# Transformer trunk: gated delta mixer, block-sparse attention, pooling, squared-ReLU FFN

A Trainium2 kernel in Tile, and a series of changes to it. Each change is traced through the code, then its result is given.

The kernel normalises 512 tokens of 1,024 features, projects them by `w_in`, and runs a gated delta recurrence, compressed and block attention, and pooling over the projections. Most large products are done as in `mm3`, which takes each fp32 operand as a high and a low `F32R` part and accumulates three matmuls in a PSUM bank. `w_out` is applied in three passes that add into `x2`, after which `x2_norm` and `x2_T` scale and transpose `x2` into `h2h` and `h2l` for a squared-ReLU FFN in eight slices. Generators interleave the stages in program order, PSUM tiles are drawn from eight one-slot tags `b0` to `b7`, and the pools on the left and right sides of SBUF are opened and closed per stage. Tile orders the engines by tile accesses and slot releases.

## The inputs

The reference program's inputs, by name, type and shape:

~~~text
x: float32 [1, 512, 1024]
norm_mix: float32 [1, 1024]
w_in: float32 [1, 1024, 2974]
conv_w: float32 [1, 4, 1152]
a_log: float32 [1, 6]
dt_bias: float32 [1, 6]
gdn_norm: float32 [1, 64]
nsa_q_norm: float32 [1, 64]
nsa_k_norm: float32 [1, 3, 64]
cmp_pos: float32 [1, 2, 32, 64]
cmp_w1: float32 [1, 2, 2048, 256]
cmp_w2: float32 [1, 2, 256, 64]
pool_w: float32 [1, 4, 64, 64]
pool_scale: float32 [1, 256]
w_out: float32 [1, 1024, 1024]
norm_ffn: float32 [1, 1024]
w_ffn1: float32 [1, 1024, 4096]
w_ffn2: float32 [1, 4096, 1024]
~~~

## The kernel

This version passes the check below. Parts that the changes do not touch are left out, as marked.

~~~python
from contextlib import ExitStack
import concourse.bass as bass
import concourse.tile as tile
from concourse import mybir
from concourse.bass import ts
from concourse.masks import make_identity
from concourse._compat import with_exitstack
F32 = mybir.dt.float32
F32R = mybir.dt.float32r
BF16 = mybir.dt.bfloat16
F16 = mybir.dt.float16
U16 = mybir.dt.uint16
I32 = mybir.dt.int32
AF = mybir.ActivationFunctionType
ALU = mybir.AluOpType
AX = mybir.AxisListType
PSUM = bass.MemoryType.PSUM
P = 128
T = 512
D = 1024
NT = T // P
KC = D // P
DFF = 4096
H = 6
HD = 64
NEG = -1e30
EPS = 1e-6
def f32v(ap):
    return ap.bitcast(F32)
@with_exitstack
def trunk_kernel(ctx, tc, x, norm_mix, w_in, conv_w, a_log, dt_bias, gdn_norm, nsa_q_norm, nsa_k_norm,
                 cmp_pos, cmp_w1, cmp_w2, pool_w, pool_scale, w_out, norm_ffn, w_ffn1, w_ffn2, out):
    nc = tc.nc
    V, S, G, PE, SY = nc.vector, nc.scalar, nc.gpsimd, nc.tensor, nc.sync
    def pool(name, bufs, side="left", space=None, reuse="tile"):
        kw = {} if space is None else {"space": space}
        return tc.tile_pool(name=name, bufs=bufs, side=side, reuse_waits=reuse, **kw)
    cst = ctx.enter_context(pool("cst", 1))
    sml = ctx.enter_context(pool("sml", 2))
    bank = ctx.enter_context(pool("bank", 1, space=PSUM))
    _n = [0]
    def nm(s):
        _n[0] += 1
        return f"{s}{_n[0]}"
    def banks(*ids):
        c = [0]
        def get():
            b_ = ids[c[0] % len(ids)]
            c[0] += 1
            return bank.tile([P, 512], F32, tag=f"b{b_}", name=nm("ps"))
        return get
    pm, pg, pn = banks(0, 1, 2), banks(4, 5), banks(7)
    pga, pgb = banks(4), banks(5)
    go = banks(3)
    pp_, ps_, pc_ = banks(3, 6), banks(3), banks(6)
    def ctile(shape, dt, name):
        return cst.tile(shape, dt, tag=name, name=name)
    r2 = ctx.enter_context(pool("r2", 1))
    N2 = 25
    def t2(shape, name, dt=F32):
        return r2.tile(shape, dt, tag="t", name=nm(name), bufs=N2)
    rgt0 = ExitStack()
    hTp = rgt0.enter_context(pool("hT", 1, side="right"))
    wsp = rgt0.enter_context(pool("wsp", 2, side="right"))
    xes = ExitStack()
    xin = xes.enter_context(pool("xin", 1, side="right"))
    ident = ctile([P, P], F32, "ident")
    make_identity(nc, ident)
    identb = ctile([P, P], BF16, "identb")
    rcp = ctile([P, 16], F32, "rcp")
    G.iota(rcp, [[1, 16]], base=1, channel_multiplier=0, allow_small_or_imprecise_dtypes=True)
    V.reciprocal(rcp, rcp)
    def bc(ap, name, n, tmp=True):
        t = xin.tile([P, n], F32, tag=name, name=name) if tmp else ctile([P, n], F32, name)
        SY.dma_start(t, ap.partition_broadcast(P))
        return t
    def rsqrt(y, a, n, p=P):
        V.tensor_single_scalar(y.bitcast(I32), a.bitcast(I32), 1, ALU.logical_shift_right)
        V.tensor_scalar(y.bitcast(I32), y.bitcast(I32), -1.0, float(0x5EF759DF - 0x80000000), ALU.mult, ALU.add)
        t = sml.tile([P, n], F32, tag=f"rs{n}", name=nm("rs"))[:p]
        for _ in range(3):
            if n == 1:
                V.scalar_tensor_tensor(t, y, a, y, ALU.mult, ALU.mult)
            else:
                V.tensor_tensor(t, y, y, ALU.mult)
                V.tensor_tensor(t, t, a, ALU.mult)
            V.scalar_tensor_tensor(y, t, -1.5, y, ALU.add, ALU.mult)
    late = []
    def load(parts, pl_=None, tag="", bufs=(1, 1, 4)):
# ... lines 90 to 92 left out
        hi, lo = (pl_.tile([P, nk, n], F32R, tag=t_ + tag, name=nm(t_), bufs=bufs[1]) for t_ in ("hi", "lo"))
        rs = []
        for k in range(0, nk, bufs[2]):
            r = pl_.tile([P, bufs[2], n], F32, tag="raw" + tag, name=nm("raw"), bufs=bufs[0])
# ... lines 97 to 100 left out
        return rs, hi, lo
    def split(rs, hi, lo, e="AG"):
        for r, k in rs:
            {"A": S.copy, "V": V.tensor_copy, "G": G.tensor_copy}[e[0]](hi[:, k], r)
            {"V": V, "G": G}[e[1]].tensor_tensor(lo[:, k], r, f32v(hi[:, k]), ALU.subtract)
        return hi, lo
    def load_half(parts, tag="", bufs=(2, 2, 2), e="AG"):
        return split(*load(parts, tag=tag, bufs=bufs), e)
    def mm3(ps, ah, al, bh, bl, start, stop, **kw):
        PE.matmul(ps, ah, bh, start=start, stop=False, **kw)
        PE.matmul(ps, ah, bl, start=False, stop=False, **kw)
        PE.matmul(ps, al, bh, start=False, stop=stop, **kw)
    def split_rows(dst_h, dst_l, ps):
        S.copy(dst_h, ps)
        V.tensor_tensor(dst_l, ps, f32v(dst_h), ALU.subtract)
    kp = tc.keep_in_program_order
    def norm_sq(i):
        ss = sml.tile([P, 1], F32, tag="ss0", name=nm("ss"))
        sq = xin.tile([P, D], F32, tag="sq", name=nm("sq"))
        kp(S.activation(sq, xw[i], AF.Square, accum_out=ss))
        nr[i] = ss
    def norm_root(i):
        ss = nr[i]
        r, t = (sml.tile([P, 1], F32, tag=t_, name=nm(t_)) for t_ in ("r1", "rs1"))
# ... lines 125 to 135 left out
    def norm_b(i):
        scr = [t2([P, T], "scr") for _ in range(2)]
        for b in range(2):
            kp(V.scalar_tensor_tensor(scr[b], xt[i][b], nr[i][0], gmix[b], ALU.mult, ALU.mult))
        nps[i] = [pg() for _ in range(2)]
        for ps, sc in zip(nps[i], scr):
            for k in range(4):
                t_ = kp(PE.transpose(ps[:, ts(k, P)], sc[:, ts(k, P)], ident))
        return t_
    def norm_c(i):
        for q, ps in enumerate(nps[i]):
            c = slice(4 * q, 4 * q + 4), ts(i, P)
            p3 = ps.rearrange("p (k t) -> p k t", k=4)
            a_ = kp(S.copy(hTh[:, c[0], c[1]], p3))
            v_ = kp(V.tensor_tensor(hTl[:, c[0], c[1]], p3, f32v(hTh[:, c[0], c[1]]), ALU.subtract))
        return a_, v_
    hTh = hTp.tile([P, KC, T], F32R, tag="hTh", name="hTh")
    hTl = hTp.tile([P, KC, T], F32R, tag="hTl", name="hTl")
    win = w_in[0]
    slab_a = ([], [])
    def load_x(i):
        t = xin.tile([P, D], F32, tag=f"x{i}", name=f"x{i}")
        SY.dma_start(t, x[0, ts(i, P), :])
        xw[i] = t
        xt[i] = [t[:, ts(b, T)] for b in range(2)]
    def dma_a(q):
        rows = slice(512 * q, 512 * q + 512)
        return load([(0, win[rows, 1536:1804]), (268, win[rows, 2700:2718])], xin, f"a{q}")
    def hi_a(q):
        rs, hi, lo = ra[q]
        for r, k in rs:
            kp(S.copy(hi[:, k], r))
    def lo_a(q):
        rs, hi, lo = ra[q]
        for r, k in rs:
            kp(V.tensor_tensor(lo[:, k], r, f32v(hi[:, k]), ALU.subtract))
        for k in range(4):
            for c, t_ in enumerate((hi, lo)):
                slab_a[c].append(t_[:, k])
    xt, xw, ra, nr, nps = {}, {}, [], {}, {}
    one1 = xin.tile([1, 1], F32, tag="one1", name="one1")
    V.memset(one1, 1.0)
    S.activation(one1, one1, AF.Square)
    load_x(0)
    grow = xin.tile([1, D], F32, tag="grow", name="grow")
    S.dma_start(grow, norm_mix[0:1, :])
    onep = xin.tile([1, P], F32, tag="onep", name="onep")
    V.memset(onep, 1.0)
    wps = pn()
    gmix = [pp_() for _ in range(2)]
    for n_ in (8, None, 8):
        if n_:
            for _ in range(n_):
                kp(PE.matmul(wps[:, 0:P], ident, ident, start=True, stop=True))
        else:
            for b in range(2):
                kp(PE.matmul(gmix[b], onep, grow[:, ts(b, T)], start=True, stop=True))
    for i in range(2):
        ra.append(dma_a(i))
        load_x(i + 1)
    load_x(3)
    BA = ctile([P, NT, 12], F32, "BA")
    gate = ctile([P, NT, 18], F32, "gate")
    aps = {}
    def proj_a(i, k0, k1):
        if k0 == 0:
            aps[i] = pm()
        ps = aps[i][:, :286]
        for k in range(k0, k1):
            ah, al = hTh[:, k, ts(i, P)], hTl[:, k, ts(i, P)]
            kp(PE.matmul(ps, ah, slab_a[0][k], start=k == 0, stop=False))
            kp(PE.matmul(ps, ah, slab_a[1][k], start=False, stop=False))
            kp(PE.matmul(ps, al, slab_a[0][k], start=False, stop=k == KC - 1))
    def block_mask(name, cond_pattern):
        t = ctile([P, P], F32, name)
        G.memset(t, 1.0)
        step, base, mult = cond_pattern
        G.affine_select(t, t, [[step, P]], ALU.is_ge, 0.0, base=base, channel_multiplier=mult)
        G.memset(t[0:64, 64:128], 0.0)
        G.memset(t[64:128, 0:64], 0.0)
        return t
    G.tensor_copy(identb, ident)
    sgt = block_mask("sgt", (-1, -1, 1))
    sle = block_mask("sle", (1, 0, -1))
    id2 = ctile([P, 64], F32, "id2")
    le64 = ctile([P, 64], F32, "le64")
    lvf = xin.tile([P, 7, 64], F32, tag="lvf", name="lvf")
    lv = ctile([P, 7, 64], U16, "lv")
    id16 = ctile([P, 64], F16, "id16")
    for p in range(2):
        h = slice(64 * p, 64 * p + 64)
        G.tensor_copy(id2[h], ident[h, h])
        G.tensor_copy(le64[h], sle[h, h])
    G.tensor_copy(id16, id2)
    blk1 = ctile([P, P], F32, "blk1")
    G.memset(blk1, 0.0)
    for p in range(2):
        G.memset(blk1[64 * p:64 * p + 64, 64 * p:64 * p + 64], 1.0)
    negf = xin.tile([P, P], F32, tag="negf", name="negf")
    G.memset(negf, 0.0)
    G.affine_select(negf, negf, [[-1, P]], ALU.is_ge, NEG, base=0, channel_multiplier=1)
    lt64 = ctile([P, 64], F32, "lt64")
    nm64 = ctile([P, 64], BF16, "nm64")
# ... lines 239 to 242 left out
    ngc = xin.tile([P, NT, 32], F32, tag="ngc", name="ngc")
    G.memset(ngc, 0.0)
    G.affine_select(ngc, ngc, [[P, NT], [-16, 32]], ALU.is_ge, NEG, base=-31, channel_multiplier=1)
    ngcb3 = ctile([P, 3 * NT * 32], BF16, "ngcb3")
    for a in range(3):
        G.tensor_copy(ngcb3[:, ts(a, NT * 32)], ngc.rearrange("p a b -> p (a b)"))
    vld = ctile([P, 1], F32, "vld")
    G.memset(vld, 1.0)
# ... lines 251 to 280 left out
    vrow = xin.tile([78, P], F32, tag="vrow", name="vrow")
# ... lines 282 to 285 left out
    SY.dma_start(vrow[70:78, :], norm_ffn[0].rearrange("(k p) -> k p", p=P))
    ps = pn()
    PE.transpose(ps[:, :78], vrow, ident[:78, :78])
    vT = ctile([P, 78], F32, "vT")
    V.tensor_copy(vT, ps[:, :78])
    cwT = ctile([P, 36], F32, "cwT")
    V.tensor_scalar(cwT, vT[:, 0:36], 0.5, None, ALU.mult)
    qn_b = bc(nsa_q_norm[0], "qn_b", HD)
    kn_b = bc(nsa_k_norm[0].rearrange("a d -> (a d)"), "kn_b", 3 * HD)
    gn_b = bc(gdn_norm[0], "gn_b", HD)
    al_b = bc(a_log[0], "al_b", H, False)
    dt_b = bc(dt_bias[0], "dt_b", H, False)
    gk_b = ctile([P, 3, HD], F32, "gk_b")
    V.tensor_tensor(gk_b, kn_b.rearrange("p (a d) -> p a d", a=3), qn_b.unsqueeze(1).to_broadcast([P, 3, HD]),
                    ALU.mult)
    gnh = ctile([P, HD], F32, "gnh")
    V.tensor_scalar(gnh, gn_b, 0.5, None, ALU.mult)
    for m in range(6):
        n = 1 << m
        G.memset(lvf[:, m], 0.0)
        for p in range(2):
            h = slice(64 * p, 64 * p + 64)
            v = lvf[h, m].rearrange("p (b t) -> p b t", t=2 * n)[:, :, 0:n]
            G.memset(v, 1.0)
            G.affine_select(v, v, [[-2 * n, 32 // n], [0, n]], ALU.is_ge, 0.0, base=-n, channel_multiplier=1)
            G.affine_select(v, v, [[2 * n, 32 // n], [0, n]], ALU.is_ge, 0.0, base=2 * n - 1, channel_multiplier=-1)
    G.memset(lvf[:, 6], 0.0)
    for p in range(2):
        h = slice(64 * p, 64 * p + 64)
        v = lvf[h, 6].rearrange("p (b t) -> p b t", t=2)[:, :, 1:2]
        G.memset(v, 1.0)
        G.affine_select(v, v, [[-2, 32], [0, 1]], ALU.is_ge, 0.0, base=0, channel_multiplier=1)
        G.affine_select(v, v, [[2, 32], [0, 1]], ALU.is_ge, 0.0, base=0, channel_multiplier=-1)
    G.tensor_copy(lv, lvf)
    consts.close()
    yTh, yTl = [None] * KC, [None] * KC
    def y_tiles(cs):
        for c in cs:
            yTh[c], yTl[c] = t2([P, T], f"yTh{c}", F32R), t2([P, T], f"yTl{c}", F32R)
    gd = ExitStack()
    gdp = gd.enter_context(pool("gd", 1))
    halves = [slice(0, 64), slice(64, 128)]
    XT, Vt = {}, {}
    VC = ctile([96, 2, HD], F32, "VC")
    KCT = ctile([P, 2, 64], F32R, "KCT")
    kr = gdp.tile([P, NT, H, HD], F32, tag="kr", name="kr")
    qr = gdp.tile([P, NT, H, HD], F32, tag="qr", name="qr")
    vb = gdp.tile([P, NT, H, HD], F32, tag="vb", name="vb")
    zt = gdp.tile([P, NT, H, HD], F32, tag="zt", name="zt")
    def heads(ap, n):
        return ap.rearrange("p (h d) -> p h d", h=n)
    for i in range(NT):
        ps = aps[i]
        S.copy(BA[:, i, :], ps[:, 0:12])
        S.copy(zt[:, i, 0:4], heads(ps[:, 12:268], 4))
        S.activation(gate[:, i, :], ps[:, 268:286], AF.Tanh, scale=0.5)
    gate1 = V.tensor_scalar(gate, gate, 0.5, 0.5, ALU.mult, ALU.add)
    xes.close()
    cmp_ = rgt0.enter_context(pool("cmp", 1, side="right"))
    nsl = [0]
    def chunks(parts):
        for q in range(2):
            nsl[0] += 1
            hi, lo = load_half([(c0, v[4 * P * q:4 * P * q + 4 * P]) for c0, v in parts], e="AV")
            yield [(4 * q + k, hi[:, k], lo[:, k]) for k in range(4)]
    def proj_tok(parts, done):
        pss = [pm() for _ in range(2)]
        for ws in chunks(parts):
            for b, ps in enumerate(pss):
                for k, wh, wl in ws:
                    for i in range(2):
                        for n_, (a_, w_) in enumerate(((hTh, wh), (hTh, wl), (hTl, wh))):
                            PE.matmul(ps[:, ts(i, 256)], a_[:, k, ts(2 * b + i, P)], w_,
                                      start=(k == 0 and n_ == 0 and i == 0),
                                      stop=(k == KC - 1 and n_ == 2 and i == 1), skip_group_check=True)
                    yield 0.64
        done([ps.rearrange("p (i n) -> p i n", i=2) for ps in pss])
    def proj_feat(cols, done):
        pss = [pm() for _ in cols]
        for ws in chunks([(P * f, win[:, c:c + P]) for f, c in enumerate(cols)]
                         if len(cols) == 1 or cols[1] != cols[0] + P else [(0, win[:, cols[0]:cols[0] + 2 * P])]):
            for f, ps in enumerate(pss):
                for k, wh, wl in ws:
                    mm3(ps, wh[:, ts(f, P)], wl[:, ts(f, P)], hTh[:, k], hTl[:, k], k == 0, k == KC - 1)
                    yield 0.64
        yield from done(pss)
    Fs = {}
    def windows(pss):
        for a, ps in enumerate(pss):
            for kv in range(2):
                F = t2([P, 528], f"F{a}{kv}")
                G.memset(F[:, 504:528], 0.0)
                src = ps[64 * kv:64 * kv + 64]
                S.copy(F[0:64, 0:512], src)
                S.copy(F[64:128, 0:511], src[:, 1:512])
                Fs[a, kv] = F
        yield 0
# ... lines 383 to 431 left out
    def unit_norm(kind):
        ss, dst = (ssk, kr) if kind == "k" else (ssq, qr)
        V.tensor_scalar(ss, ss, 0.5, 0.5 * EPS, ALU.mult, ALU.add)
        rs = ctile([P, NT, H], F32, f"rs{kind}")
        rsqrt(rs.rearrange("p i h -> p (i h)"), ss.rearrange("p i h -> p (i h)"), 24)
        if kind == "k":
            V.tensor_tensor(rs, rs, sbt, ALU.mult)
        else:
            V.tensor_scalar(rs, rs, 0.125, None, ALU.mult)
        for i in range(NT):
            V.tensor_tensor(dst[:, i], dst[:, i], rs[:, i].unsqueeze(2).to_broadcast([P, H, HD]), ALU.mult)
    def prep_heads(src, kg, qn, dst):
        n = len(dst)
        X = [t2([P, 4, P], "X") for _ in range(NT)]
        for b in range(2):
            scr = t2([P, 2, 4, HD], "qks")
            s_ = scr[:, :, 0:n]
            ss = sml.tile([P, 2, n], F32, tag=f"ssp{n}", name=nm("ss"))
            r = sml.tile([P, 2, n], F32, tag=f"rp{n}", name=nm("r"))
# ... lines 451 to 494 left out
    def compress_half(a, q):
# ... lines 496 to 508 left out
        w2 = cmp_.tile([P, 2, HD], F32, tag="w2", name=nm("w2"))
        S.dma_start(w2, cmp_w2[0, a].rearrange("(m p) d -> p m d", p=P))
        hid = cmp_.tile([P, 256], F32, tag="hid", name=nm("hid"))
# ... lines 512 to 515 left out
        hh = cmp_.tile([P, 128], F32, tag="hh", name=nm("hh"))
        ht = cmp_.tile([P, 128], F32, tag="ht", name=nm("ht"))
# ... lines 518 to 520 left out
        if a == 0:
# ... lines 522 to 524 left out
            kcs = cmp_.tile([64, HD], F32, tag="kcs", name=nm("kcs"))
            ss = sml.tile([P, 1], F32, tag="ss1", name=nm("ss"))
            r = sml.tile([P, 1], F32, tag="r1", name=nm("r"))
# ... lines 528 to 531 left out
            kx = cmp_.tile([64, 2, P], F32, tag="hid", name=nm("kx"))
            S.copy(kx[:, 0, 0:HD].bitcast(F32R), kcs)
            S.copy(kx[:, 0, HD:P].bitcast(F32R), kcs)
            V.tensor_tensor(kx[:, 1, 0:HD], kcs, kx[:, 0, 0:HD], ALU.subtract)
            V.tensor_tensor(kx[:, 1, HD:P], kcs, kx[:, 0, 0:HD], ALU.subtract)
            kq = acc[:, 0:128]
            for b in range(2):
                PE.transpose(kq[:, ts(b, 64)], kx[:, b, :], ident[:64, :64])
            S.copy(KCT.rearrange("p k (b n) -> p b k n", b=2), kq[:, 0:128].rearrange("p (b k n) -> p b k n", b=2, k=2))
        else:
            vp = acc[:, 384:512]
            for rep in range(3):
                for kv in range(2):
                    for m in range(2):
                        PE.matmul(vp[32 * rep:32 * rep + 32, ts(kv, HD)], hh[:, 64 * m + 32 * kv:64 * m + 32 * kv + 32],
                                  w2[:, m, :], start=(m == 0), stop=(m == 1))
            S.copy(VC, vp[0:96, 0:128].rearrange("p (k d) -> p k d", k=2))
    PW = ctile([P, 2, P], F32, "PW")
# ... lines 550 to 553 left out
    def pooling(f, ps):
        A = t2([P, 528], "pA")
        M = t2([P, T], "pM")
        G.memset(A[:, 0:16], 0.0)
        S.copy(A[:, 16:528], ps)
        cur, lo, sums = A, 0, {}
        for w in ((2, 4) if f == 0 else (2, 4, 8, 16)):
            nx = t2([P, 528], "pw")
            d = w // 2
            lo += d
            V.tensor_tensor(nx[:, lo:528], cur[:, lo:528], cur[:, lo - d:528 - d], ALU.add)
            sums[w] = cur = nx
        for a in range(2):
# ... lines 567 to 577 left out
        V.scalar_tensor_tensor(yTl[6 + f], pp, sc, f32v(yTh[6 + f]), ALU.mult, ALU.subtract)
    def gate_z(c0, ps, src):
        for b in range(2):
            n = src[b].shape[-1]
            t = t2([P, 2, 256], "zs")[:, :, :n]
            S.activation(t, src[b], AF.Tanh, scale=0.5)
            zo = zt[:, 2 * b:2 * b + 2].rearrange("p i h d -> p i (h d)")[:, :, c0:c0 + n]
            V.scalar_tensor_tensor(zo, t, 1.0, src[b], ALU.add, ALU.mult)
            for i in range(2 * b, 2 * b + 2):
                z3 = zt[:, i, c0 // HD:(c0 + n) // HD, :]
                G.tensor_tensor(z3, z3, gnh.unsqueeze(1).to_broadcast([P, n // HD, HD]), ALU.mult)
    def vcopy(b0, pss):
        for b in range(2):
            if b not in Vt:
                Vt[b] = t2([P, 2, 4, HD], "Vt")
            S.copy(Vt[b][:, :, b0:b0 + 2, :], pss[b][:, :, 0:128].rearrange("p i (k d) -> p i k d", k=2))
    def conv_slab(cols):
        fs = {"q": 0, "k": 384, "v": 768, "u": 2718}
        def done(pss):
            for (kind, j), ps in zip(cols, pss):
                if kind == "u":
                    pooling(j, ps)
                else:
                    conv(kind, j, ps)
                    if kind != "v" and j == 2:
                        unit_norm(kind)
                yield 0.5
        yield from proj_feat([fs[k] + P * j for k, j in cols], done)
    gs = gd.enter_context(pool("gs", 1))
    gte = ExitStack()
    gt = gte.enter_context(pool("gt", 1))
    GB = dict(kT=2, D1=2, LT=4, QK=4, qdT=4, tmp=3, gls=2, vn=2, S=3, L16=4)
    for a in range(2):
        GB.update({f"X{a}": 1, f"IX{a}": 1, f"TT1{a}": 1, f"T{a}": 4, f"R{a}": 2})
    def bch(r):
        return r.unsqueeze(2).to_broadcast([P, H, HD])
    def bs(m):
        return m.unsqueeze(1).to_broadcast([P, 6, 64])
    def w1t(shape, name, tag=None, dt=F32):
        tag = tag or name
        pl_ = gs if tag in ("LT", "QK", "qdT", "gls", "vn", "S", "tmp") else gt
        return pl_.tile(shape, dt, tag=tag, name=nm(name), bufs=GB[tag])
    def hcol(s_):
        return 2 * (s_ % 3) + s_ // 3
    def v6(ps):
        return ps[:, 0:384].rearrange("p (s c) -> p s c", s=6)
    def head_T(src):
        ps = pp_()
        for j in range(3):
            PE.transpose(ps[:, ts(j, P)], src[:, 2 * j:2 * j + 2, :].rearrange("p a d -> p (a d)"), ident)
        return ps[:, 0:384].rearrange("p (j a t) -> p j a t", j=3, a=2)
    def decayed(dst, kT, qT, dec):
        for hp in range(2):
            kk = pp_()
            for j in range(3):
                for p in range(2):
                    PE.matmul(kk[halves[p], ts(j, 64)], kT[halves[hp], j, p], qT[halves[hp], j, p], start=True, stop=True)
            yield 0.3
            ss = slice(3 * hp, 3 * hp + 3)
            V.tensor_tensor(dst[:, ss], kk[:, 0:192].rearrange("p (s c) -> p s c", s=3), dec[:, ss], ALU.mult)
# ... lines 638 to 659 left out
    def gdn_prep_q(i):
# ... lines 661 to 678 left out
        have.add(("q", i))
    def sysmm(pb, lhsT, rhs):
        ps = pb()
        for s_ in range(6):
            for p in range(2):
                PE.matmul(ps[halves[p], ts(s_, 64)], lhsT(halves[p], s_), rhs(halves[p], s_), start=True, stop=True)
        return v6(ps)
    def at(t):
        return lambda h, s_: t[h, s_]
    WI = [[gt.tile([P, 6, 64], F16, tag=f"W{a}{m}", name=f"W{a}{m}") for m in range(7)] for a in range(2)]
    with tc.issue_after(gate1.ins):
        for ws in zip(*WI):
            for w_ in ws:
                V.tensor_copy(w_, bs(id16))
    def gdn_solve(i):
        d = grp[i]
        LT = d["LT"]
        ln = i % 2
        pb = (pga, pgb)[ln]
        def tl(name, tag, dt=F32):
            return w1t([P, 6, 64], name, f"{tag}{ln}", dt)
        T16, TT16 = WI[ln][0], WI[ln][6]
        V.copy_predicated(TT16, bs(lv[:, 6]), d["L16"])
        for m in range(6):
            W = WI[ln][m]
            yp = sysmm(pb, at(d["L16"]), (lambda h, s_: id16[h]) if m == 0 else at(T16))
            V.copy_predicated(W, bs(lv[:, m]), yp)
            yield 0.33
            if m:
                nt = tl("T16", "T", F16)
                S.copy(nt, sysmm(pb, at(TT16), at(W)))
                yield 0.33
                tt = tl("TT16", "T", F16)
                S.copy(tt, sysmm(pb, at(W), at(TT16)))
                T16, TT16 = nt, tt
                yield 0.33
        X, IX = tl("X", "X"), tl("IX", "IX")
        def residual():
            V.tensor_tensor(IX, bs(id2), X, ALU.subtract)
            r = tl("R", "R", F16)
            V.tensor_tensor(r, IX, sysmm(pb, lambda h, s_: LT[h, s_], at(X)), ALU.subtract)
            return r
        G.tensor_copy(X, T16)
        r = residual()
        yield 0.8
        V.tensor_tensor(X, sysmm(pb, at(TT16), at(r)), X, ALU.add)
        yield 0.33
        TT1 = tl("TT1", "TT1")
        V.tensor_tensor(TT1, sysmm(pb, at(r), at(TT16)), TT16, ALU.add)
        t16 = tl("TT16", "T", F16)
        S.copy(t16, TT1)
        yield 0.33
        r = residual()
        yield 0.8
        d["TT"] = LT
        V.tensor_tensor(d["TT"], sysmm(pb, at(r), at(t16)), TT1, ALU.add)
        yield 0.33
        yield from until(("q", i))
        ke = kr[:, i]
        S.mul(ke, sysmm(pb, lambda h, s_: ke[h, hcol(s_)], at(d["TT"])), -1.0)
        yield 0.8
    def gdn_step(t, St):
# ... lines 741 to 782 left out
    def gdn_out(i):
        o = vb[:, i]
        sq = w1t([P, H, HD], "sq", "tmp")
        ss = sml.tile([P, H], F32, tag="ss6", name=nm("ss"))
        r = sml.tile([P, H], F32, tag="r6", name=nm("r"))
# ... lines 788 to 798 left out
    def now(gen):
        for _ in gen:
            pass
# ... lines 802 to 817 left out
    def tok4(ps, n):
        return [p_.rearrange("p i (h d) -> p i h d", h=n) for p_ in ps]
# ... lines 820 to 832 left out
        def kw(ps):
            vcopy(0, ps)
            prep_heads([p_[:, :, 128:256].rearrange("p i (h d) -> p i h d", h=2) for p_ in ps], 2, 0, (10, 12))
        yield from proj_tok([(0, win[:, 2316:2572])], kw)
        def vw(ps):
            vcopy(2, ps)
            gate_z(0, ps, [p_[:, :, 128:256] for p_ in ps])
# ... lines 840 to 842 left out
    def until(*names):
        while not have.issuperset(names):
            yield -1
    def in_turn(gens):
        gens = list(gens)
        while gens:
            for g_ in list(gens):
                c = next(g_, None)
                if c is None:
                    gens.remove(g_)
                else:
                    yield c
    def solves():
        for i in range(2):
            yield from gdn_prep_k(i)
        for ab in ((0, 1), (2, 3)):
            yield from until(*(("k", i) for i in ab))
            yield from in_turn(gdn_solve(i) for i in ab)
            have.add(ab)
    def preps():
        yield from until("q")
        for i in range(4):
            if i == 2:
                yield from gdn_prep_k(2)
                yield from gdn_prep_k(3)
            yield from gdn_prep_q(i)
    def scans():
        yield from until("v")
        St = w1t([P, 3, HD], "S")
        V.memset(St, 0.0)
        for t in range(2 * NT + 1):
            yield from until((0, 1) if t < 4 else (2, 3))
            if t == 4:
                y_tiles((0, 1, 2))
            St = yield from gdn_step(t, St)
    def compress():
        yield from until("F")
        for a in range(2):
            for q in range(2):
                yield from compress_half(a, q)
# ... lines 883 to 891 left out
    gte.close()
    x2p = ctx.enter_context(pool("x2p", 1, side="right"))
    x2 = [x2p.tile([P, D], F32, tag=f"x2{i}", name=f"x2{i}") for i in range(NT)]
    wr = ctx.enter_context(pool("wr", 2, side="right"))
    nwe = ExitStack()
    nw = nwe.enter_context(pool("nw", 2, side="right"))
    wop = [nwe.enter_context(pool(f"wo{n}", n, side="right")) for n in (4, 6)]
    gd.close()
    fe = ExitStack()
    wq = fe.enter_context(pool("wq", 2))
    pn, pt_, pa = banks(0, 1), banks(2, 6), banks(7)
    def cmp_probs(kv):
        s3 = nw.tile([P, 12, 32], F32, tag="s3", bufs=1, name=nm("s3"))
        for i0 in range(0, 12, 6):
            sc = pn()
            for n_ in range(i0, i0 + 6):
                PE.matmul(sc[:, ts(n_ - i0, 64)], XT[3 * kv + n_ // 4][:, ts(n_ % 4, P)], KCT[:, kv], start=(n_ == i0),
                          stop=(n_ == i0 + 5), skip_group_check=True)
            sv = sc[:, 0:384].rearrange("p (s b n) -> p b s n", b=2, n=32)
            V.tensor_tensor(s3[:, i0:i0 + 6], sv[:, 0], ngcb3.rearrange("p (s n) -> p s n", n=32)[:, i0:i0 + 6], ALU.add)
            V.tensor_tensor(s3[:, i0:i0 + 6], sv[:, 1], s3[:, i0:i0 + 6], ALU.add)
        mx = sml.tile([P, 12], F32, tag="mx12", name=nm("mx"))
        sm = sml.tile([P, 12], F32, tag="sm12", name=nm("sm"))
        pc = nw.tile([P, NT, 3, 32], F32, tag="pc", bufs=1, name=nm("pc"))
        V.tensor_reduce(mx, s3, AX.X, ALU.max)
        pv = pc.rearrange("p i g n -> p g i n")
        for gg in range(3):
            V.tensor_tensor(pv[:, gg], s3[:, 4 * gg:4 * gg + 4], mx[:, 4 * gg:4 * gg + 4].unsqueeze(2).to_broadcast([P, 4, 32]),
                            ALU.subtract)
        S.activation(pc, pc, AF.Exp)
        V.tensor_reduce(sm, pc.rearrange("p i g n -> p (i g) n"), AX.X, ALU.add)
        V.reciprocal(sm, sm)
        s2 = sm.rearrange("p (i g) -> p i g", g=3)
        V.tensor_tensor(s2, s2, gate.rearrange("p i (h c) -> p i h c", c=3)[:, :, 3 * kv:3 * kv + 3, 0], ALU.mult)
        V.tensor_tensor(sm[:, 0:3], sm[:, 0:3], vld.to_broadcast([P, 3]), ALU.mult)
        V.tensor_tensor(pc.rearrange("p i g n -> p (i g) n"), pc.rearrange("p i g n -> p (i g) n"),
                        sm.unsqueeze(2).to_broadcast([P, 12, 32]), ALU.mult)
        tp = pt_()
        for i in range(NT):
            PE.transpose(tp[0:96, ts(i, P)], pc[:, i].rearrange("p g n -> p (g n)"), ident)
        pt = nw.tile([96, T], F32, tag=f"pcT{kv}", bufs=1, name=nm("pcT"))
        S.copy(pt, tp[0:96])
        return pt
    BLKS = ([(0, i) for i in range(4)], [(1, i) for i in range(1, 4)] + [(3, 3)], [(2, 2), (2, 3)])
    def probs(h, br, out):
        kv = h // 3
        kb = 6 + 4 * br + 2 * kv
        sm = sml.tile([P, NT], F32, tag="sm4", bufs=4, name=nm("sm"))
        for i in range(NT):
# ... lines 941 to 945 left out
            mx = sml.tile([P, 1], F32, tag="mx", bufs=4, name=nm("mx"))
            V.tensor_reduce(mx, sc[:, 0:n], AX.X, ALU.max, negate=True)
            p_ = nw.tile([P, n], F32, tag=f"P{i}", name=nm("P"))
# ... lines 949 to 958 left out
    def values(acc, h, br, Ps):
        a = h % 2
        for b, blks in enumerate(BLKS):
# ... lines 962 to 965 left out
            pt = nw.tile([P, n], F32, tag=f"pt{b}", name=nm("pt"))
# ... lines 967 to 1000 left out
    def finish(gen, pr, acc):
        yield from gen
        y_tiles((3 + pr,))
        split_rows(yTh[3 + pr], yTl[3 + pr], acc)
        have.add(("y", 3 + pr))
    pcT = {}
    wo = {}
    def load_w(pl_, view, tag, e):
        n, m = view.shape[1:]
        hi, lo = (pl_.tile([P, n, m], F32R, tag=tag if tag == "wo" else t_ + tag, name=nm(t_ + tag)) for t_ in ("h", "l"))
        for k in range(0, n, 1024 // m):
            k = slice(k, k + 1024 // m)
            r = wr.tile([P, 1024 // m, m], F32, tag="raw", name=nm("raw"))
            SY.dma_start(r, view[:, k])
            split([(r, k)], hi, lo, e)
        return hi, lo
    def load_wo(*cs):
        for c in cs:
            wo[c] = load_w(wop[c < 4], w_out[0, ts(c, P), :].unsqueeze(1), "wo", "AV")
    w1s = []
    PASS = [(6,7),(0,1,2),(3,4,5)]
    def load_w1(q):
        return load_w(wq, w_ffn1[0, :, 256 * q:256 * q + 256].rearrange("(k p) n -> p k n", p=P), "w1", "AV")
    po = banks(4, 5), banks(4, 5, 6)
    def out_tile(cl, i, hf):
        cs = slice(512 * hf, 512 * hf + 512)
        ps = po[cl[-1] < 6]()
        for n_, c in enumerate(cl):
            mm3(ps, yTh[c][:, ts(i, P)], yTl[c][:, ts(i, P)], wo[c][0][:, 0, cs], wo[c][1][:, 0, cs],
                n_ == 0, n_ == len(cl) - 1)
        V.tensor_tensor(x2[i][:, cs], ps, x2[i][:, cs], ALU.add)
    def out_part(cl, hf):
        for i in range(NT):
            out_tile(cl, i, hf)
            yield 0.64 * len(cl)
    def out_gdn():
        for cl in PASS[:-1]:
            load_wo(*cl)
            if cl is PASS[0]:
                for i in range(NT):
                    SY.dma_start(x2[i], x[0, ts(i, P), :])
            yield from until(*(("y", c) for c in cl if 2 < c < 6))
            for hf in range(2):
                yield from out_part(cl, hf)
        load_wo(*PASS[-1])
        w1s.extend(load_w1(q) for q in range(2))
    side_by_side((60, attentions()), (60, out_gdn()))
    pt_, pm = banks(0, 1), banks(2, 3, 7)
    h2h = [t2([P, T], "h2h", F32R) for _ in range(KC)]
    h2l = [t2([P, T], "h2l", F32R) for _ in range(KC)]
    def x2_norm(i):
        sq = nw.tile([P, D], F32, tag="sq", bufs=1, name=nm("sq"))
        ss, r, t = (sml.tile([P, 1], F32, tag=t_, name=nm(t_)) for t_ in ("ssx", "rx", "tx"))
        S.activation(sq, x2[i], AF.Square, accum_out=ss)
        V.tensor_scalar(ss, ss, 0.5 / D, 0.5 * EPS, ALU.mult, ALU.add)
        V.tensor_single_scalar(r.bitcast(I32), ss.bitcast(I32), 1, ALU.logical_shift_right)
        V.tensor_scalar(r.bitcast(I32), r.bitcast(I32), -1.0, float(0x5EF759DF - 0x80000000), ALU.mult, ALU.add)
        for _ in range(3):
            (V if i == NT - 1 else G).tensor_scalar(t, r, r, ss, ALU.mult, ALU.mult)
            (V if i == NT - 1 else G).tensor_scalar(r, t, -1.5, r, ALU.add, ALU.mult)
        dg = nw.tile([P, P], F32, tag="dg", name=nm("dg"))
        V.tensor_scalar(dg, ident, r, None, ALU.mult)
        return dg
    def x2_T(i, dg):
        for hf in range(2):
            tp = pt_()
            for k in range(4):
                PE.matmul(tp[:, ts(k, P)], x2[i][:, ts(4 * hf + k, P)], dg, start=True, stop=True)
            ks = [(k, vT[:, 70 + k:71 + k], tp[:, ts(k % 4, P)]) for k in range(4 * hf, 4 * hf + 4)]
            for k, gk, t_ in ks:
                S.activation(h2h[k][:, ts(i, P)], t_, AF.Copy, scale=gk)
            for k, gk, t_ in ks:
                V.scalar_tensor_tensor(h2l[k][:, ts(i, P)], t_, gk, f32v(h2h[k][:, ts(i, P)]), ALU.mult, ALU.subtract)
    dg = None
    for i in range(NT):
        for hf in range(2):
            out_tile(PASS[-1], i, hf)
        if i:
            x2_T(i - 1, dg)
        dg = x2_norm(i)
    x2_T(NT - 1, dg)
    nwe.close()
    gp = fe.enter_context(pool("gp", 1, side="right"))
    NE = 8
    FE = DFF // NE // P
    NP = FE // 2
    def ffn1(ps, w, f, tok):
        for k in range(KC):
            mm3(ps[:, tok], w[0][:, k, ts(f, P)], w[1][:, k, ts(f, P)], h2h[k][:, tok], h2l[k][:, tok],
                k == 0, k == KC - 1)
    def b_parts(src):
        hi, lo = (gp.tile([P, NP, T], F32R, tag=t_, name=nm(t_), bufs=6) for t_ in ("bh", "bl"))
        S.copy(hi, src)
        V.tensor_tensor(lo, src, f32v(hi), ALU.subtract)
        return hi, lo
    def a_parts(n, src):
        hi, lo = (t2([P, NP, 256], t_, F32R) if (n, t_) in IN_R2 else gp.tile([P, NP, 256], F32R, tag=f"{t_}{n}",
                                                                                name=nm(t_)) for t_ in ("ah", "al"))
        S.copy(hi, src)
        G.tensor_tensor(lo, src, f32v(hi), ALU.subtract)
        return hi, lo
    IN_R2 = [(n, "ah") for n in range(1, 8)] + [(n, "al") for n in (1, 2)]
    def w2_parts(e):
        raw = [gp.tile([P, NP, D], F32, tag=f"w2r{a}", name=nm("w2r")) for a in range(2)]
# ... lines 1105 to 1109 left out
        t1 = gp.tile([P, NP, T], F32, tag="t1", name=nm("t1"))
        B = {}
# ... lines 1112 to 1122 left out
        return B
    tok = [slice(0, 256), slice(256, 512)]
    acc = {}
    for e in range(NE):
        gF = gp.tile([P, NP, 2, T], F32, tag="gF", name=nm("gF"))
        fl = []
        for q in range(e * NP, (e + 1) * NP):
            w = w1s.pop(0) if w1s else load_w1(q)
            fl += [(w, 0), (w, 1)]
        def relu2(ps, n):
            o = gF[:, n // 2, n % 2]
            S.activation(o, ps, AF.Relu)
            S.activation(o, o, AF.Square)
        n0 = 0
        if e == 0:
            pss = [pm() for _ in range(3)]
            for t_ in tok:
                for ps, (w, f) in zip(pss, fl):
                    ffn1(ps, w, f, t_)
            for n0, ps in enumerate(pss):
# ... lines 1143 to 1145 left out
        for n in range(n0, FE):
            ps = pm()
            ffn1(ps, *fl[n], slice(0, T))
            relu2(ps, n)
        B = w2_parts(e)
        (a11, a12), (a21, a22) = ([gF[:, :, f, t_] for f in range(2)] for t_ in tok)
        A = {}
        s1, s2, s4, s3 = (gp.tile([P, NP, 256], F32, tag="gS", name=nm("gS"), bufs=3) for _ in range(4))
# ... lines 1154 to 1164 left out
        X, Y, Z = (0, 1), (2, 3), (6, 7)
        for n, bk, first, outs in ((1, X, True, ((0, 0),)), (2, Z, True, ((0, 0),)), (5, Y, True, ((1, 1),)), (6, X, False, ((0, 1),)),
                                   (3, Y, False, ((0, 1),)), (7, X, False, ((1, 1),)), (4, X, False, ((1, 0),))):
            if first:
                for t_ in range(2):
                    acc[bk, t_] = bank.tile([P, 512], F32, tag=f"b{bk[t_]}", name=nm("ps"))
# ... lines 1171 to 1182 left out
_INS = ["x", "norm_mix", "w_in", "conv_w", "a_log", "dt_bias", "gdn_norm", "nsa_q_norm", "nsa_k_norm", "cmp_pos",
        "cmp_w1", "cmp_w2", "pool_w", "pool_scale", "w_out", "norm_ffn", "w_ffn1", "w_ffn2"]
_OUTS = [((1, 512, 1024), "float32")]
def kernel(**inputs):
# ... lines 1187 to 1193 left out
    for name in _INS:
        a = _np.ascontiguousarray(inputs[name])
        arrays[f"in_{name}_dram"] = a
        args.append(nc.dram_tensor(f"in_{name}_dram", a.shape, _mybir.dt.from_np(a.dtype), kind="ExternalInput").ap())
    for i, (shape, dtype) in enumerate(_OUTS):
        dt = _mybir.dt.from_np(_np.dtype(dtype))
        args.append(nc.dram_tensor(f"out_{i}_dram", shape, dt, kind="ExternalOutput").ap())
# ... lines 1201 to 1205 left out
~~~

## The check

Each version is built for the chip and then run in the instruction-level simulator with its race detector on. The run must end, and the outputs must be finite and agree with the reference within bounds. A version can fail by a data race (a PSUM bank conflict among them), a semaphore race, a deadlock, NaN or inf, wrong values, a read of memory that it has not written, or a refusal by the build. The simulator fills memory that was never written with NaN and refuses most reads of bytes that still belong to an earlier tile. Tile gives a tile its slot at its first write; tiles of one tag take their slots in the order in which the code first writes them, while other ready work may be reordered; a deadlock over slots is found when the kernel is built.

## Change 1, to the kernel above

~~~diff
--- before.py
+++ after.py
@@ -1060,25 +1060,30 @@
             (V if i == NT - 1 else G).tensor_scalar(r, t, -1.5, r, ALU.add, ALU.mult)
         dg = nw.tile([P, P], F32, tag="dg", name=nm("dg"))
         V.tensor_scalar(dg, ident, r, None, ALU.mult)
-        return dg
-    def x2_T(i, dg):
+        PE.matmul(rps[:, ts(i, P)], ones, dg, start=True, stop=True)
+        S.copy(rows[:, ts(i, P)], rps[:, ts(i, P)])
+    def x2_T(i):
         for hf in range(2):
             tp = pt_()
             for k in range(4):
-                PE.matmul(tp[:, ts(k, P)], x2[i][:, ts(4 * hf + k, P)], dg, start=True, stop=True)
+                PE.transpose(tp[:, ts(k, P)], x2[i][:, ts(4 * hf + k, P)], ident)
             ks = [(k, vT[:, 70 + k:71 + k], tp[:, ts(k % 4, P)]) for k in range(4 * hf, 4 * hf + 4)]
             for k, gk, t_ in ks:
                 S.activation(h2h[k][:, ts(i, P)], t_, AF.Copy, scale=gk)
             for k, gk, t_ in ks:
                 V.scalar_tensor_tensor(h2l[k][:, ts(i, P)], t_, gk, f32v(h2h[k][:, ts(i, P)]), ALU.mult, ALU.subtract)
-    dg = None
+    ones = nw.tile([P, P], F32, tag="ones", bufs=1, name="ones")
+    G.memset(ones, 1.0)
+    rows = x2p.tile([P, T], F32, tag="rows", name="rows")
+    rps = bank.tile([P, 512], F32, tag="b6", name=nm("ps"))
     for i in range(NT):
         for hf in range(2):
             out_tile(PASS[-1], i, hf)
         if i:
-            x2_T(i - 1, dg)
-        dg = x2_norm(i)
-    x2_T(NT - 1, dg)
+            x2_T(i - 1)
+            x2_norm(i - 1)
+    x2_T(NT - 1)
+    x2_norm(NT - 1)
     nwe.close()
     gp = fe.enter_context(pool("gp", 1, side="right"))
     NE = 8
@@ -1131,7 +1136,7 @@
             fl += [(w, 0), (w, 1)]
         def relu2(ps, n):
             o = gF[:, n // 2, n % 2]
-            S.activation(o, ps, AF.Relu)
+            V.scalar_tensor_tensor(o, ps, 0.0, rows, ALU.max, ALU.mult)
             S.activation(o, o, AF.Square)
         n0 = 0
         if e == 0:
~~~

The change transposes `x2` unscaled, spreads each token's root into `rows` through a `ones` matmul into `rps`, and multiplies by `rows` in `relu2`. Two things are to be checked: whether `rps` and the `out_tile` tiles of tag `b6` can each get the one slot in first-write order, and whether `rows` holds each token's positive root on every partition when `relu2` reads it.

`out_tile(PASS[-1], ...)` draws from `banks(4, 5, 6)`, because `cl[-1]` is 5. The pass over `(0,1,2)` drew eight tiles from that counter, so the last pass gets `b6, b4, b5, b6, b4, b5, b6, b4`. Pool `bank` has one slot per tag. `rps` takes `b6` at its first write, the matmul of `x2_norm(0)` in trip `i` = 1. It comes after the `b6` tile of token block 1 and before that of block 3, `hf` = 0.

`rps` stays held until `S.copy` in `x2_norm(3)`. That copy needs the matmul with the last `dg`, which needs the `Square` of `x2[3]`, which needs the `V.tensor_tensor` of block 3, `hf` = 0. That add reads a `b6` tile whose first matmul waits for the slot of `rps`. The circle closes. The FFN matmuls, which would free the two weight pairs in `w1s`, wait behind it for `h2h`.

`rows` is correct: `r` starts negative and flips sign three times, and `ones` against diagonal `dg` puts each root on all partitions.

Verdict: it deadlocks.

Result: the version deadlocked.

~~~text
DeadlockException: Deadlock detected!
Tile hw11081_6211 (needed by I-6215, InstTensorCopy from kernel.py::104) is waiting for a slot of tag 'hw1' of pool 'wq' (bufs=2); all of that tag's slots are held by hw1891_5268, hw1895_5278.
Tile raw1087_6223 (needed by I-6224, InstDMACopy from kernel.py::1014) is waiting for a slot of tag 'raw' of pool 'wr' (bufs=2); all of that tag's slots are held by raw1083_6213, raw1084_6217.
Tile ps1018_5734 (needed by I-5735, InstMatmult from kernel.py::110) is waiting for a slot of tag 'b6' of pool 'bank' (bufs=1); all of that tag's slots are held by ps997_5579.
If the tiles on a line above must be live at the same time, raise bufs= for their tag or give some of them another tag.
  line 1206, in kernel: with _tile.TileContext(nc, schedule_with_timeline_sim=True) as tc:
~~~

## Change 2, to the kernel above

~~~diff
--- before.py
+++ after.py
@@ -219,8 +219,8 @@
     sle = block_mask("sle", (1, 0, -1))
     id2 = ctile([P, 64], F32, "id2")
     le64 = ctile([P, 64], F32, "le64")
-    lvf = xin.tile([P, 7, 64], F32, tag="lvf", name="lvf")
-    lv = ctile([P, 7, 64], U16, "lv")
+    lvf = xin.tile([P, 6, 64], F32, tag="lvf", name="lvf")
+    lv = ctile([P, 6, 64], U16, "lv")
     id16 = ctile([P, 64], F16, "id16")
     for p in range(2):
         h = slice(64 * p, 64 * p + 64)
@@ -309,13 +309,6 @@
             G.memset(v, 1.0)
             G.affine_select(v, v, [[-2 * n, 32 // n], [0, n]], ALU.is_ge, 0.0, base=-n, channel_multiplier=1)
             G.affine_select(v, v, [[2 * n, 32 // n], [0, n]], ALU.is_ge, 0.0, base=2 * n - 1, channel_multiplier=-1)
-    G.memset(lvf[:, 6], 0.0)
-    for p in range(2):
-        h = slice(64 * p, 64 * p + 64)
-        v = lvf[h, 6].rearrange("p (b t) -> p b t", t=2)[:, :, 1:2]
-        G.memset(v, 1.0)
-        G.affine_select(v, v, [[-2, 32], [0, 1]], ALU.is_ge, 0.0, base=0, channel_multiplier=1)
-        G.affine_select(v, v, [[2, 32], [0, 1]], ALU.is_ge, 0.0, base=0, channel_multiplier=-1)
     G.tensor_copy(lv, lvf)
     consts.close()
     yTh, yTl = [None] * KC, [None] * KC
@@ -339,14 +332,14 @@
         S.copy(BA[:, i, :], ps[:, 0:12])
         S.copy(zt[:, i, 0:4], heads(ps[:, 12:268], 4))
         S.activation(gate[:, i, :], ps[:, 268:286], AF.Tanh, scale=0.5)
-    gate1 = V.tensor_scalar(gate, gate, 0.5, 0.5, ALU.mult, ALU.add)
+    V.tensor_scalar(gate, gate, 0.5, 0.5, ALU.mult, ALU.add)
     xes.close()
     cmp_ = rgt0.enter_context(pool("cmp", 1, side="right"))
     nsl = [0]
     def chunks(parts):
         for q in range(2):
             nsl[0] += 1
-            hi, lo = load_half([(c0, v[4 * P * q:4 * P * q + 4 * P]) for c0, v in parts], e="AV")
+            hi, lo = load_half([(c0, v[4 * P * q:4 * P * q + 4 * P]) for c0, v in parts], e="AV" if nsl[0] < 5 else "AG")
             yield [(4 * q + k, hi[:, k], lo[:, k]) for k in range(4)]
     def proj_tok(parts, done):
         pss = [pm() for _ in range(2)]
@@ -685,11 +678,6 @@
         return v6(ps)
     def at(t):
         return lambda h, s_: t[h, s_]
-    WI = [[gt.tile([P, 6, 64], F16, tag=f"W{a}{m}", name=f"W{a}{m}") for m in range(7)] for a in range(2)]
-    with tc.issue_after(gate1.ins):
-        for ws in zip(*WI):
-            for w_ in ws:
-                V.tensor_copy(w_, bs(id16))
     def gdn_solve(i):
         d = grp[i]
         LT = d["LT"]
@@ -697,21 +685,21 @@
         pb = (pga, pgb)[ln]
         def tl(name, tag, dt=F32):
             return w1t([P, 6, 64], name, f"{tag}{ln}", dt)
-        T16, TT16 = WI[ln][0], WI[ln][6]
-        V.copy_predicated(TT16, bs(lv[:, 6]), d["L16"])
         for m in range(6):
-            W = WI[ln][m]
+            W = tl("W", "T", F16)
+            V.tensor_copy(W, bs(id16))
             yp = sysmm(pb, at(d["L16"]), (lambda h, s_: id16[h]) if m == 0 else at(T16))
             V.copy_predicated(W, bs(lv[:, m]), yp)
             yield 0.33
+            nt = W
             if m:
                 nt = tl("T16", "T", F16)
                 S.copy(nt, sysmm(pb, at(TT16), at(W)))
                 yield 0.33
-                tt = tl("TT16", "T", F16)
-                S.copy(tt, sysmm(pb, at(W), at(TT16)))
-                T16, TT16 = nt, tt
-                yield 0.33
+            tt = tl("TT16", "T", F16)
+            S.copy(tt, sysmm(pb, at(W), (lambda h, s_: id16[h]) if m == 0 else at(TT16)))
+            T16, TT16 = nt, tt
+            yield 0.33
         X, IX = tl("X", "X"), tl("IX", "IX")
         def residual():
             V.tensor_tensor(IX, bs(id2), X, ALU.subtract)
@@ -901,15 +889,15 @@
     wq = fe.enter_context(pool("wq", 2))
     pn, pt_, pa = banks(0, 1), banks(2, 6), banks(7)
     def cmp_probs(kv):
-        s3 = nw.tile([P, 12, 32], F32, tag="s3", bufs=1, name=nm("s3"))
-        for i0 in range(0, 12, 6):
-            sc = pn()
-            for n_ in range(i0, i0 + 6):
-                PE.matmul(sc[:, ts(n_ - i0, 64)], XT[3 * kv + n_ // 4][:, ts(n_ % 4, P)], KCT[:, kv], start=(n_ == i0),
-                          stop=(n_ == i0 + 5), skip_group_check=True)
-            sv = sc[:, 0:384].rearrange("p (s b n) -> p b s n", b=2, n=32)
-            V.tensor_tensor(s3[:, i0:i0 + 6], sv[:, 0], ngcb3.rearrange("p (s n) -> p s n", n=32)[:, i0:i0 + 6], ALU.add)
-            V.tensor_tensor(s3[:, i0:i0 + 6], sv[:, 1], s3[:, i0:i0 + 6], ALU.add)
+        sc = pn()
+        PE.matmul(sc[:, 0:384], identb, ngcb3, start=True, stop=False, skip_group_check=True)
+        for gg in range(3):
+            for i in range(NT):
+                c = slice(P * gg + 32 * i, P * gg + 32 * i + 32)
+                for b in range(2):
+                    PE.matmul(sc[:, c], XT[3 * kv + gg][:, ts(i, P)], KCT[:, b, 32 * kv:32 * kv + 32], start=False,
+                              stop=(gg == 2 and i == 3 and b == 1), skip_group_check=True)
+        s3 = sc[:, 0:384].rearrange("p (s n) -> p s n", n=32)
         mx = sml.tile([P, 12], F32, tag="mx12", name=nm("mx"))
         sm = sml.tile([P, 12], F32, tag="sm12", name=nm("sm"))
         pc = nw.tile([P, NT, 3, 32], F32, tag="pc", bufs=1, name=nm("pc"))
~~~

The change builds `W` inside `gdn_solve` from tag `T` instead of `WI`, drops mask level 6, moves some splits to GPSIMD, and accumulates mask and scores in PSUM in `cmp_probs`. Two things are to be checked: whether four slots per `T` tag serve `W`, `T16` and `TT16` in first-write order, and whether `KCT[:, b, 32 * kv:32 * kv + 32]` selects the parts of head `kv` that `compress_half` stores.

Each lane of `gdn_solve` first-writes tag `T` as `W`, `tt` at `m` = 0, then `W`, `nt`, `tt` at each later level. The fifth tile is `tt` of `m` = 1. By then the first `W`, serving as `T16`, has had its last reader, the matmuls of `yp`, which stand before `nt`. Live tiles are the old `TT16`, `W`, `nt` and `tt`, so four slots serve. The next `W` reuses the slots that the matmuls of `tt` release. Mask level 6 is not needed, since `tt` at `m` = 0 is `W` transposed through `id16`.

In `compress_half` the columns of `kq` run `(b k n)`: part `b`, head `k`, block `n`. The `S.copy` into `KCT.rearrange("p k (b n) -> p b k n", b=2)` stores part `b` of head `k` at `KCT[:, k, 32 * b + n]`. `KCT[:, b, 32 * kv:32 * kv + 32]` reads head `b`, part `kv`. For `kv` = 0 the scores sum the high parts of both heads; for `kv` = 1 they sum the two low remainders. The softmax in `pc` is finite but wrong, and so is the output.

Verdict: it gives wrong values.

Result: the version gave wrong values.

~~~text
output 0 (1, 512, 1024): relative error 7.248e-02 (under 2e-2 is asked for); farthest at (0, 461, 952): 117.3973388671875 for 44.64558029174805
~~~

## Change 3, to the kernel above

~~~diff
--- before.py
+++ after.py
@@ -1065,7 +1065,7 @@
         for hf in range(2):
             tp = pt_()
             for k in range(4):
-                PE.matmul(tp[:, ts(k, P)], x2[i][:, ts(4 * hf + k, P)], dg, start=True, stop=True)
+                PE.transpose(tp[:, ts(k, P)], x2[i][:, ts(4 * hf + k, P)], ident)
             ks = [(k, vT[:, 70 + k:71 + k], tp[:, ts(k % 4, P)]) for k in range(4 * hf, 4 * hf + 4)]
             for k, gk, t_ in ks:
                 S.activation(h2h[k][:, ts(i, P)], t_, AF.Copy, scale=gk)
~~~

In `x2_T` the change replaces the matmul of each `x2[i]` block against `dg` with a `PE.transpose` of that block against `ident`. Two things are to be checked: whether `tp` receives each block with features on partitions and tokens along the columns, as the `h2h` and `h2l` writes expect, and whether the per-token factor `r` computed in `x2_norm` is applied on the path from `x2` to the output.

`PE.transpose(tp[:, ts(k, P)], x2[i][:, ts(4 * hf + k, P)], ident)` takes a block with 128 tokens on partitions and 128 features along columns. Its output has features on partitions and tokens along columns. The writes into `h2h[k][:, ts(i, P)]` and `h2l[k][:, ts(i, P)]` expect this, with `vT[:, 70 + k:71 + k]` as one `norm_ffn` weight per feature partition. The layout holds.

The root `r` is local to `x2_norm` and leaves it only inside `dg`, the identity with row `t` scaled by `r` of token `t`. The matmul against `dg` computed the block's transpose with column `t` multiplied by that root. `x2_T` still receives `dg` but reads `ident` in its place, so the roots of the blocks are dropped.

`h2h` and `h2l` thus hold `x2` times the feature weight, without normalisation. `relu2` squares the result, so each token's FFN term is off by the factor one over `r` squared, and the values are wrong.

Verdict: it gives wrong values.

Result: the version gave wrong values.

~~~text
output 0 (1, 512, 1024): relative error 1.454e+02 (under 2e-2 is asked for); farthest at (0, 168, 824): 166301.5625 for 595.5890502929688
~~~

## Change 4, to the kernel above

~~~diff
--- before.py
+++ after.py
@@ -309,13 +309,6 @@
             G.memset(v, 1.0)
             G.affine_select(v, v, [[-2 * n, 32 // n], [0, n]], ALU.is_ge, 0.0, base=-n, channel_multiplier=1)
             G.affine_select(v, v, [[2 * n, 32 // n], [0, n]], ALU.is_ge, 0.0, base=2 * n - 1, channel_multiplier=-1)
-    G.memset(lvf[:, 6], 0.0)
-    for p in range(2):
-        h = slice(64 * p, 64 * p + 64)
-        v = lvf[h, 6].rearrange("p (b t) -> p b t", t=2)[:, :, 1:2]
-        G.memset(v, 1.0)
-        G.affine_select(v, v, [[-2, 32], [0, 1]], ALU.is_ge, 0.0, base=0, channel_multiplier=1)
-        G.affine_select(v, v, [[2, 32], [0, 1]], ALU.is_ge, 0.0, base=0, channel_multiplier=-1)
     G.tensor_copy(lv, lvf)
     consts.close()
     yTh, yTl = [None] * KC, [None] * KC
~~~

The change removes the memsets and selects that fill `lvf[:, 6]`, leaving the shapes of `lvf` and `lv`, the copy between them and the code of `gdn_solve` as they were. Two things are to be checked: whether every element of `lvf` that `G.tensor_copy(lv, lvf)` reads has been written, and whether `lv[:, 6]` holds the mask that `copy_predicated` into `TT16` needs.

`lvf` is `xin.tile([P, 7, 64], F32, ...)`, 448 elements a partition. The loop `for m in range(6):` runs `G.memset(lvf[:, m], 0.0)` and then sets its pattern, so levels 0 to 5 are written, 384 elements. The removed lines were the writers of level 6. `G.tensor_copy(lv, lvf)` names the whole tile and reads all 448 elements on each partition, 64 of them never written. The simulator refuses that read, so the version stops at this copy.

Level 6 also has a use. `V.copy_predicated(TT16, bs(lv[:, 6]), d["L16"])` needs ones at row 2b, column 2b + 1 of each half and zeros elsewhere. That puts the first off-diagonal entries into the transposed inverse beside the identity. With the writers gone, `lv[:, 6]` would be whatever the slot held, and `TT16` would take arbitrary entries of `L16`, on a chip too. `gdn_solve` reads `lv` only after the copy has filled it, so the unwritten read of `lvf` is met first.

Verdict: it reads memory that it has not written, or goes out of bounds.

Result: the version read memory that it had not written, or went out of bounds.

~~~text
RuntimeError: Attempt to read data for sbuf tensor lvf_148 (id: 30) accessed memory that's partially uninitialized
~~~
